# A change to a kernel

A Trainium2 kernel in Tile. Each change is traced through the code before it is run; then its result is given, and at the end why.

## The inputs

From the reference program:

~~~python
D_MODEL = 1024
BATCH = 1
SEQ = 512
DEPTH = 2
N_A = DEPTH // 2
N_B = DEPTH - N_A
HG_HEADS = 8
HG_EXPAND = 128
HG_FDIM = HG_HEADS * HG_EXPAND
HG_HEAD_V = D_MODEL // HG_HEADS
HG_CHUNK = 64
DA_HEADS = 8
DA_HEAD_DIM = D_MODEL // (2 * DA_HEADS)
DA_V_DIM = 2 * DA_HEAD_DIM
DA_QDIM = DA_HEADS * 2 * DA_HEAD_DIM
DA_VDIM_TOTAL = DA_HEADS * DA_V_DIM
Q_BLOCK = 128
REL_BUCKETS = 32
REL_MAX_DIST = 128
D_FF = 2816
CONV_W = 3
EPS = 1e-6
kernel_name = 'yoco_hgrn2_diffattn_convffn'
_drawn_inputs = setup_inputs
def setup_inputs(seed: int = 0) -> dict:
    key = jax.random.key(seed)
    ks = jax.random.split(key, 22)
    def nrm(k, shape, scale):
        return jax.random.normal(k, shape, jnp.float32) * scale
    def gain(k, shape):
        return 1.0 + nrm(k, shape, 0.02)
    D = D_MODEL
    return {
        'x': nrm(ks[0], (BATCH, SEQ, D), 1.0),
        'a_w_in': nrm(ks[1], (N_A, D, 3 * HG_FDIM + HG_HEADS * HG_HEAD_V), D ** -0.5),
        'a_w_out': nrm(ks[2], (N_A, HG_HEADS * HG_HEAD_V, D), (HG_HEADS * HG_HEAD_V) ** -0.5),
        'a_gnorm': gain(ks[3], (N_A, HG_HEADS * HG_HEAD_V)),
        'a_lb_logits': nrm(ks[4], (N_A + 1, HG_FDIM), 0.5),
        'b_w_q': nrm(ks[5], (N_B, D, DA_QDIM), D ** -0.5),
        'b_w_o': nrm(ks[6], (N_B, DA_VDIM_TOTAL, D), DA_VDIM_TOTAL ** -0.5),
        'b_lam_q1': nrm(ks[7], (N_B, DA_HEAD_DIM), 0.1),
        'b_lam_k1': nrm(ks[8], (N_B, DA_HEAD_DIM), 0.1),
        'b_lam_q2': nrm(ks[9], (N_B, DA_HEAD_DIM), 0.1),
        'b_lam_k2': nrm(ks[10], (N_B, DA_HEAD_DIM), 0.1),
        'b_subln': gain(ks[11], (N_B, DA_V_DIM)),
        'kv_norm': gain(ks[12], (D,)),
        'kv_w': nrm(ks[13], (D, DA_QDIM + DA_VDIM_TOTAL), D ** -0.5),
        'rel_table': nrm(ks[14], (REL_BUCKETS, DA_HEADS), 0.5),
        'norm_mix': gain(ks[15], (DEPTH, D)),
        'norm_ffn': gain(ks[16], (DEPTH, D)),
        'ffn_w_up': nrm(ks[17], (DEPTH, D, 2 * D_FF), D ** -0.5),
        'ffn_conv_w': nrm(ks[18], (DEPTH, CONV_W, 2 * D_FF), CONV_W ** -0.5),
        'ffn_conv_b': nrm(ks[19], (DEPTH, 2 * D_FF), 0.02),
        'ffn_w_down': nrm(ks[20], (DEPTH, D_FF, D), D_FF ** -0.5),
        'final_norm': gain(ks[21], (D,)),
    }
def setup_inputs(seed=0):
    import zlib
    import numpy as np
    out = dict(_drawn_inputs(seed))
    spreads = {}
    factors = {'a_gnorm': 4.178,
     'b_lam_k1': 24.272,
     'b_lam_q2': 21.912,
     'b_lam_k2': 33.955,
     'b_subln': 24.53,
     'kv_norm': 4.083,
     'norm_ffn': 2.907,
     'final_norm': 7.537,
     'b_lam_q1': 8.0,
     'ffn_conv_b': 2.777}
    for name, (base, spread) in spreads.items():
        noise = np.random.default_rng([zlib.crc32(name.encode()), seed]).standard_normal(out[name].shape)
        drawn = base * np.exp(spread * noise) if base else spread * noise
        out[name] = __import__('jax').numpy.asarray(drawn.astype(out[name].dtype))
    for name, factor in factors.items():
        out[name] = (out[name] * factor).astype(out[name].dtype)
    return out
~~~

## The kernel

This version passes the check below. Parts that the changes do not touch are left out, as marked.

~~~python
import math
from contextlib import ExitStack
import numpy as np
import concourse.bass as bass
import concourse.tile as tile
from concourse import mybir
from concourse._compat import with_exitstack
F32 = mybir.dt.float32
F32R = mybir.dt.float32r
I32 = mybir.dt.int32
AF = mybir.ActivationFunctionType
ALU = mybir.AluOpType
AX = mybir.AxisListType
PSUM = bass.MemoryType.PSUM
P = 128
T = 512
D = 1024
KD = D // P
NH = 8
# ... lines 20 to 25 stand in the diff
    def enter(self, ctx):
        tc = self.tc
        self.cp = ctx.enter_context(tc.tile_pool(name="const", bufs=1))
        self.wp = ctx.enter_context(tc.tile_pool(name="weights", bufs=3))
# ... lines 30 to 36 stand in the diff
            self.nc.sync.dma_start(t, src)
        return t
    def split(self, x, hi, lo, gain=None):
        nc = self.nc
        if gain is None:
            nc.scalar.copy(hi, x)
            nc.vector.tensor_tensor(lo, x, hi.bitcast(F32), ALU.subtract)
        else:
            nc.scalar.activation(hi, x, AF.Identity, scale=gain)
            nc.vector.scalar_tensor_tensor(lo, x, gain, hi.bitcast(F32), ALU.mult, ALU.subtract)
    def x_split(self, n, g, pool=None):
        pool = pool or self.xp
        g = None if g is None else self.gain(g, n)
        hi = pool.tile([P, T], F32R, tag="xs", name=f"xh{n}", bufs=2 * KD)
        lo = pool.tile([P, T], F32R, tag="xs", name=f"xl{n}", bufs=2 * KD)
        self.split(self.x[n], hi, lo, g)
        return hi, lo
# ... lines 54 to 59 stand in the diff
            self.split(st[:, :width], hi[:, :width], lo[:, :width])
        else:
            for k in range(width // cols):
                c = slice(k * cols, (k + 1) * cols)
                self.split(st[:, c], hi[:, c], lo[:, c], self.gain(gain, k0 + k))
        return hi, lo
    def mm3(self, out, s, m, start, stop):
        mm = self.nc.tensor.matmul
# ... lines 68 to 75 stand in the diff
            j = k - w[2] if len(w) > 2 else k
            c = slice(j * P, (j + 1) * P)
            self.mm3(ps, (hi[:, c], lo[:, c]), xs[k], k == first, k == last)
    def proj_first(self, items, xs, last=KD - 1):
        for ps, w in items:
# ... lines 81 to 86 stand in the diff
            nc.scalar.activation(acc, x, AF.Square)
        else:
            sq = self.sp.tile([P, T], F32, tag="sq", name="sq", bufs=2)
            nc.scalar.activation(sq, x, AF.Square)
            nc.vector.tensor_tensor(acc, acc, sq, ALU.add)
    def rsqrt(self, ms, name):
        v, sp = self.nc.vector, self.sp
        def tmp(dt=F32):
            return sp.tile([P, 4], dt, tag="rs", name=f"rs_{name}", bufs=6)
        i, j = tmp(I32), tmp(I32)
        v.tensor_scalar(i, ms.bitcast(I32), 1, None, ALU.logical_shift_right)
        v.tensor_scalar(j, i, -1.0, float(0x5F3759DF), ALU.mult, ALU.add)
        r = j.bitcast(F32)
        for _ in range(3):
            t, u, rn = tmp(), tmp(), tmp()
            v.scalar_tensor_tensor(t, r, -0.5, ms, ALU.mult, ALU.mult)
            v.tensor_tensor(u, t, r, ALU.mult)
            v.scalar_tensor_tensor(rn, u, 1.5, r, ALU.add, ALU.mult)
            r = rn
# ... lines 106 to 112 stand in the diff
        nc.vector.tensor_scalar(ms, ss[:, 0:4], 1.0 / n, EPS, ALU.mult, ALU.add)
        rc = sp.tile([P, 4], F32, tag="rcol", name=f"rcol_{name}")
        nc.vector.tensor_copy(rc, self.rsqrt(ms, name))
# ... lines 116 to 149 stand in the diff
            om = hp.tile([P, NH], F32, tag="om", name="om")
            s.activation(lb, dl, AF.Sigmoid)
            s.activation(om, dl, AF.Sigmoid, scale=-1.0)
# ... lines 153 to 156 left out
            oacc = hp.tile([P, T], F32, tag="oacc", name="oacc")
            ys = [(hp.tile([P, T], F32R, tag=f"yh{h}", name=f"yh{h}"),
                   hp.tile([P, T], F32R, tag=f"yl{h}", name=f"yl{h}")) for h in range(NH)]
            def big(tag, name, bufs):
# ... lines 161 to 174 stand in the diff
                        c = slice((k % 4) * 256, (k % 4) * 256 + 256)
                        self.mm3(ps[:, :256], (xs[k][0][:, tk], xs[k][1][:, tk]), (hi[:, c], lo[:, c]),
                                 k == 0, k == KD - 1)
                    s.activation(vt[:, j], ps[:, :256], AF.Identity, scale=rc[:, j:j + 1])
                return vt
            def prep(h, f_ps, q_ps):
                tmp = lambda nm: big("tmp", nm, 4)
                fe = tmp("fe")
                v.tensor_tensor(fe, f_ps, rb, ALU.mult)
                sf, sn = tmp("sf"), tmp("sn")
                s.activation(sf, fe, AF.Sigmoid)
                s.activation(sn, fe, AF.Sigmoid, scale=-1.0)
# ... lines 187 to 193 stand in the diff
                s.activation(sq, qe, AF.Sigmoid)
                r1 = hp.tile([P, 10, P], F32, tag="r1", name="r1", bufs=2)
# ... lines 196 to 202 left out
                v.tensor_tensor(r1[:, 8], r1[:, 9], F4[:, 1], ALU.mult)
                suf = hp.tile([P, 2, P], F32, tag="suf", name="suf")
                tot = hp.tile([P, P], F32, tag="tot", name="tot")
# ... lines 206 to 212 stand in the diff
                v.tensor_tensor(k4v[:, 0:2], kv_[:, 0:2], suf, ALU.mult)
                ks[4] = k4
                r2 = hp.tile([P, 7, 32, 4], F32, tag="r2", name="r2", bufs=1)
# ... lines 216 to 225 left out
                v.tensor_tensor(su2[:, 1], t4[:, 2], t4[:, 3], ALU.mult)
# ... lines 227 to 238 stand in the diff
                    v.tensor_tensor(q16v[:, i_], r2[:, ty], bc4(t4[:, 0]), ALU.mult)
                b, tt = 16, tot16
                while b < 128:
                    n = T // (2 * b)
# ... lines 243 to 249 stand in the diff
                    v.tensor_tensor(half(kn)[:, 0], half(ks[b])[:, 0], bcb(tv[:, 1]), ALU.mult)
# ... lines 251 to 254 left out
                far = hp.tile([P, 3, P], F32, tag="far", name="far")
                q128 = qs[128]
                v.tensor_scalar(far[:, 0], q128[:, 256:384], tt[:, 1:2], None, ALU.mult)
                v.tensor_scalar(far[:, 1], q128[:, 384:512], tt[:, 2:3], None, ALU.mult)
                v.tensor_scalar(far[:, 2], far[:, 1], tt[:, 1:2], None, ALU.mult)
# ... lines 260 to 266 stand in the diff
                    row = slice(32 * g, 32 * g + 32)
                    mm(pa[row, c * P:c * P + 80], ks[1][:, st], r1[:, :, 8 * bk:8 * bk + 8],
# ... lines 269 to 275 stand in the diff
                       qs[16][:, 32 * bk + 16:32 * bk + 32], start=True, stop=True, tile_position=(0, 32 * g))
                for u in range(8):
                    c, g = u // 2, u % 2
                    mm(pb[64 * g:64 * g + 32, 64 + c * 32:96 + c * 32], ks[32][:, 64 * u:64 * u + 32],
                       qs[32][:, 64 * u + 32:64 * u + 64], start=True, stop=True, tile_position=(0, 64 * g))
# ... lines 281 to 287 stand in the diff
                mm(ch(pc, 1), ch(k128, 0), far[:, 0], start=True, stop=True)
                mm(ch(pc, 2), ch(k128, 0), far[:, 2], start=True, stop=True)
# ... lines 290 to 294 left out
                sdv = sdt.rearrange("p c (n i) -> p c i n", i=4)
                mk = self.mask
                p1 = pav[:, :, 0:80].rearrange("p c (y n) -> p c y n", y=10)
                m1 = mk[:, 0:80].rearrange("p (y n) -> p y n", y=10)
# ... lines 299 to 312 stand in the diff
                    row = slice(32 * g, 32 * g + 32)
                    s.copy(sct[row, :, 32 * g:32 * g + 32], sdt[row])
                for g in range(2):
                    row = slice(64 * g, 64 * g + 32)
                    s.copy(sct[row, :, 64 * g + 32:64 * g + 64],
                           pb[row, 64:192].rearrange("p (c o) -> p c o", c=4))
                s.copy(sct[0:64, :, 64:128], pb[0:64, 192:448].rearrange("p (c o) -> p c o", c=4))
# ... lines 320 to 326 stand in the diff
                    n0 = (0, 3, 5)
# ... lines 328 to 330 left out
            def gate(h, g_ps):
                ge, sg = big("tmp", "ge", 4), big("tmp", "sg", 4)
                v.tensor_tensor(ge, g_ps, rb, ALU.mult)
                s.activation(sg, ge, AF.Sigmoid)
# ... lines 335 to 376 stand in the diff
                self.proj(ps, w, ys, range(k0, k0 + wd), 0, kt - 1)
            finish(n, ps)
    def ffn(self, layer, xs, acc, on_tile):
        tc, nc, a = self.tc, self.nc, self.a
# ... lines 381 to 392 stand in the diff
                u = us[count % 3]
# ... lines 394 to 401 left out
            def pair(j, pg, pv):
                cg = conv(pg, j)
                s.activation(cg, cg, AF.Silu)
                cv = conv(pv, KF + j)
# ... lines 406 to 477 stand in the diff
                t = ap.tile([P, T], F32, tag=tag, name=tag)
                v.tensor_tensor(t, ps, by, ALU.mult)
                return t
            def values(qt):
# ... lines 482 to 488 stand in the diff
                        c = slice((k % 4) * 256, (k % 4) * 256 + 256)
                        self.mm3(ps[:, :256], (xkv[k][0][:, tk], xkv[k][1][:, tk]), (hi[:, c], lo[:, c]),
                                 k == 0, k == KD - 1)
                    s.activation(vt[:, j], ps[:, :256], AF.Identity, scale=rc[:, j:j + 1])
# ... lines 493 to 574 stand in the diff
    with ExitStack() as ctx:
# ... lines 576 to 583 stand in the diff
            def on_tile(n):
                if g is not None:
# ... lines 586 to 600 stand in the diff
        t.ffn(0, xs, acc, nxt[2])
        if stop == "x2":
            return dump()
        xs, acc, nxt = nxt[0], nxt[1], stage(4)
# ... lines 605 to 607 left out
        xs, acc, nxt = nxt[0], nxt[1], stage(None)
# ... lines 609 to 619 stand in the diff
    k, n = w.shape
    return np.ascontiguousarray(w.reshape(k // P, P, n // P, P).transpose(2, 1, 0, 3).reshape(n // P, P, k))
# ... lines 622 to 641 left out
    rel = 128 - (np.arange(384) - 127)
# ... lines 643 to 646 left out
    hot = np.zeros((32, 384), np.float32)
# ... lines 648 to 651 left out
    neg = np.broadcast_to(np.where(rel >= 0, 0, -1e30).astype(np.float32), (NH, 384))
    return hot, np.ascontiguousarray(neg)
def pack(i):
    hot, neg = t5_buckets()
# ... lines 656 to 659 left out
    d = {
        "x_t": np.ascontiguousarray(i["x"][0].T).reshape(KD, P, T),
        "w_fqg": fqg,
        "w_i": by_quarter(iv),
# ... lines 664 to 674 stand in the diff
        "w_down": np.stack([by_tile(w) for w in i["ffn_w_down"]]),
# ... lines 676 to 685 stand in the diff
def kernel(**inputs):
# ... lines 687 to 698 left out
~~~

## The check

Each version is built for the chip and then run in the instruction-level simulator with its race detector on. The run must end, and the outputs must be finite and agree with the reference within bounds. A version can fail by a data race, a semaphore race, a deadlock, NaN or inf, wrong values, a read of memory that it has not written, or a refusal by the build. The simulator fills memory that was never written with NaN and refuses most reads of bytes that still belong to an earlier tile. Tile gives a tile its slot at its first write; tiles of one tag take their slots in the order in which the code first writes them, while other ready work may be reordered; a deadlock over slots is found when the kernel is built. The race detector takes semaphore waits and drains, with what follows from them, as order. Queue order serves between TensorE's matmuls and transposes, except in the row-tile case below; on another engine it does not order a compute instruction's write after an earlier compute instruction's read, whatever the distance. It also counts as data races, when nothing orders them, two engines on one PSUM bank and 32-partition quadrant, reads included; two matmuls from different row tiles of one tiling mode into one bank and quadrant; and two Pool instructions in which different Q7 cores both read or both write the same 16 partitions, the cores being counted from each operand's start partition. A wait on an engine's compute instruction covers its earlier compute instructions. Most reads of SBUF or PSUM bytes last written under another tensor's name are refused, padding included.

## Change 1, to the kernel above

~~~diff
--- before.py
+++ after.py
@@ -20,6 +20,7 @@
 DFF = 2816
 KF = DFF // P
 EPS = 1e-6
+KB, QB = 6, 3
 class Trunk:
     def __init__(self, tc, a, o):
         self.tc, self.nc, self.a, self.o = tc, tc.nc, a, o
@@ -30,7 +31,6 @@
         self.xp = ctx.enter_context(tc.tile_pool(name="xsplit", bufs=2 * KD))
         self.sp = ctx.enter_context(tc.tile_pool(name="small", bufs=2))
         self.dp = ctx.enter_context(tc.tile_pool(name="scratch", bufs=1, space=bass.MemoryType.DRAM))
-        self.ps = ctx.enter_context(tc.tile_pool(name="psum", bufs=1, space=PSUM))
     def const(self, shape, name, src=None, dt=F32):
         t = self.cp.tile(shape, dt, tag=name, name=name)
         if src is not None:
@@ -54,6 +54,8 @@
     def weights(self, src, width=1024, gain=None, k0=0, cols=P):
         st = self.wp.tile([P, 1024], F32, tag="wst", name="wst", bufs=3)
         self.nc.sync.dma_start(st[:, :width], src)
+        return self.weight_parts(st, width, gain, k0, cols)
+    def weight_parts(self, st, width=1024, gain=None, k0=0, cols=P):
         hi = self.wp.tile([P, 1024], F32R, tag="whi", name="whi")
         lo = self.wp.tile([P, 1024], F32R, tag="wlo", name="wlo")
         if gain is None:
@@ -68,8 +70,12 @@
         mm(out, s[0], m[0], start=start, stop=False)
         mm(out, s[0], m[1], start=False, stop=False)
         mm(out, s[1], m[0], start=False, stop=stop)
-    def bank(self, tag, bufs):
-        return self.ps.tile([P, T], F32, tag=tag, name=tag, bufs=bufs)
+    def banks(self, ctx, name, **tags):
+        self.ps = ctx.enter_context(self.tc.tile_pool(name=f"ps_{name}", bufs=1, space=PSUM, reuse_waits="tile"))
+        self.tags = tags
+    def bank(self, tag="mm"):
+        n, size = self.tags[tag]
+        return self.ps.tile([P, size * T], F32, tag=tag, name=tag, bufs=n)
     def proj(self, ps, w, xs, ks, first=0, last=KD - 1):
         hi, lo = w[0], w[1]
         for k in ks:
@@ -81,6 +87,10 @@
             self.proj(ps, w, xs, range(last))
         for ps, w in items:
             self.proj(ps, w, xs, [last])
+    def proj_across(self, items, xs):
+        for k in range(KD):
+            for ps, w in items:
+                self.proj(ps, w, xs, [k])
     def sq_add(self, acc, x, first):
         nc = self.nc
         if first:
@@ -106,7 +116,7 @@
         return r
     def rstd(self, acc, name, n=D):
         nc, sp = self.nc, self.sp
-        ss = self.bank("mm", 4)
+        ss = self.bank("mm")
         for c in range(4):
             nc.tensor.matmul(ss[:, c:c + 1], acc[:, c * P:(c + 1) * P], self.ones[:, 0:1], start=True, stop=True)
         ms = sp.tile([P, 4], F32, tag="rms", name=f"rms_{name}")
@@ -116,34 +126,44 @@
         dg = sp.tile([P, 4, P], F32, tag="rdiag", name=f"rdiag_{name}", bufs=1)
         for c in range(4):
             nc.vector.tensor_scalar(dg[:, c], self.ident, rc[:, c:c + 1], None, ALU.mult)
-        rb_ps = self.bank("mm", 4)
+        rb_ps = self.bank("mm")
         nc.tensor.matmul(rb_ps, self.ones, dg.rearrange("p c t -> p (c t)"), start=True, stop=True)
         rb = sp.tile([P, T], F32, tag="rbc", name=f"rbc_{name}")
         nc.scalar.copy(rb, rb_ps)
-        return rb, rc
+        return rb, rc, rb_ps
     def setup(self):
         nc, a = self.nc, self.a
-        self.ident = self.const([P, P], "ident", a["c_ident"])
+        self.gains = self.cp.tile([P, 7, KD], F32, tag="gains", name="gains")
+        nc.scalar.dma_start(self.gains, a["gains"])
+        self.x = [self.const([P, T], f"x{n}") for n in range(KD)]
         self.ones = self.const([P, P], "ones")
         nc.gpsimd.memset(self.ones, 1.0)
-        self.eps = self.const([P, 1], "eps")
-        nc.gpsimd.memset(self.eps, EPS)
-        self.gains = self.const([P, 7, KD], "gains", a["gains"])
-        self.mask = self.const([P, 144], "mask", a["c_mask"], I32)
-        self.lbl = self.const([P, 2, NH], "lbl", a["lb"])
-        self.x = [self.const([P, T], f"x{n}") for n in range(KD)]
-        self.cw = self.const([P, 2, 3, 2 * KF], "cw", a["conv_w"])
-        self.cb = self.const([P, 2, 2 * KF], "cb", a["conv_b"])
-        self.subg = self.const([P, 1], "subg", a["subln"])
-        self.bias_vector()
+    def setup_rest(self):
+        nc, a = self.nc, self.a
+        pk = self.cp.tile([P, 497], F32, tag="pack", name="pack")
+        nc.scalar.dma_start(pk, a["pack"])
+        self.ident = pk[:, 0:128]
+        self.lbl = pk[:, 128:144].rearrange("p (r h) -> p r h", r=2)
+        self.cw = pk[:, 144:408].rearrange("p (l i n) -> p l i n", l=2, i=3)
+        self.cb = pk[:, 408:496].rearrange("p (l n) -> p l n", l=2)
+        self.subg = pk[:, 496:497]
+        self.mask = self.cp.tile([P, 144], I32, tag="mask", name="mask")
+        nc.scalar.dma_start(self.mask, a["c_mask"])
     def gain(self, which, n):
         return self.gains[:, which, n:n + 1]
-    def hgrn(self, xs, acc, on_tile):
+    def hgrn(self, start, xs, acc, on_tile):
         tc, nc, a, sp = self.tc, self.nc, self.a, self.sp
         v, s = nc.vector, nc.scalar
         with ExitStack() as ctx:
             hp = ctx.enter_context(tc.tile_pool(name="hgrn", bufs=1))
-            rb, rc = self.rstd(acc, "n0")
+            self.banks(ctx, "hgrn", mm=(4, 1), at=(4, 1))
+            f_w, q_w = start
+            f_ps, q_ps = self.bank(), self.bank()
+            self.proj_across([(f_ps, f_w), (q_ps, q_w)], xs)
+            self.setup_rest()
+            for n in range(KD):
+                self.sq_add(acc, self.x[n], n == 0)
+            rb, rc, _ = self.rstd(acc, "n0")
             dl = hp.tile([P, NH], F32, tag="dl", name="dl")
             v.tensor_tensor(dl, self.lbl[:, 0], self.lbl[:, 1], ALU.subtract)
             lb = hp.tile([P, NH], F32, tag="lb", name="lb")
@@ -161,14 +181,14 @@
                 return hp.tile([P, T], F32, tag=tag, name=name, bufs=bufs)
             def project(n):
                 w = self.weights(a["w_fqg"][n])
-                ps = self.bank("mm", 4)
+                ps = self.bank("mm")
                 self.proj(ps, w, xs, range(KD))
                 return ps
             def values(qt):
                 ws = [self.weights(a["w_i"][qt, hf]) for hf in range(2)]
                 vt = hp.tile([P, 4, 256], F32, tag="vt", name="vt", bufs=2)
                 for j in range(4):
-                    ps = self.bank("mm", 4)
+                    ps = self.bank("mm")
                     tk = slice(j * P, (j + 1) * P)
                     for k in range(KD):
                         hi, lo = ws[k // 4]
@@ -187,7 +207,7 @@
                 F = big("F", "F", 1)
                 v.tensor_scalar(F, sf, om[:, h:h + 1], lb[:, h:h + 1], ALU.mult, ALU.add)
                 ks = {}
-                ks[1] = big("K", "k1", 5)
+                ks[1] = big("K", "k1", KB)
                 v.tensor_scalar(ks[1], sn, om[:, h:h + 1], None, ALU.mult)
                 qe, sq = tmp("qe"), tmp("sq_")
                 v.tensor_tensor(qe, q_ps, rb, ALU.mult)
@@ -206,7 +226,7 @@
                 v.tensor_tensor(suf[:, 1], F4[:, 2], F4[:, 3], ALU.mult)
                 v.tensor_tensor(suf[:, 0], F4[:, 1], suf[:, 1], ALU.mult)
                 v.tensor_tensor(tot, F4[:, 0], suf[:, 0], ALU.mult)
-                k4 = big("K", "k4", 5)
+                k4 = big("K", "k4", KB)
                 kv_, k4v = by4(ks[1]), by4(k4)
                 s.copy(k4v[:, 3], kv_[:, 3])
                 v.tensor_tensor(k4v[:, 2], kv_[:, 2], F4[:, 3], ALU.mult)
@@ -227,12 +247,12 @@
                 v.tensor_tensor(su2[:, 0], t4[:, 1], su2[:, 1], ALU.mult)
                 v.tensor_tensor(tot16, t4[:, 0], su2[:, 0], ALU.mult)
                 by16 = lambda t: t.rearrange("p (n i o) -> p i n o", i=4, o=4)
-                k16 = big("K", "k16", 5)
+                k16 = big("K", "k16", KB)
                 s.copy(by16(k16)[:, 3], by16(k4)[:, 3])
                 v.tensor_tensor(by16(k16)[:, 2], by16(k4)[:, 2], bc4(t4[:, 3]), ALU.mult)
                 v.tensor_tensor(by16(k16)[:, 0:2], by16(k4)[:, 0:2], bc4(su2), ALU.mult)
                 ks[16] = k16
-                qs = {16: big("Q", "q16", 3)}
+                qs = {16: big("Q", "q16", QB)}
                 q16v = by16(qs[16])
                 s.copy(q16v[:, 0], r2[:, 0])
                 for i_, ty in ((1, 1), (2, 4), (3, 6)):
@@ -243,7 +263,7 @@
                     tv = tt.rearrange("p (n h) -> p h n", h=2)
                     half = lambda t: t.rearrange("p (n h o) -> p h n o", h=2, o=b)
                     bcb = lambda t: t.unsqueeze(2).broadcast_to([P, n, b])
-                    qn, kn = big("Q", f"q{2 * b}", 3), big("K", f"k{2 * b}", 5)
+                    qn, kn = big("Q", f"q{2 * b}", QB), big("K", f"k{2 * b}", KB)
                     s.copy(half(qn)[:, 0], half(qs[b])[:, 0])
                     v.tensor_tensor(half(qn)[:, 1], half(qs[b])[:, 1], bcb(tv[:, 0]), ALU.mult)
                     s.copy(half(kn)[:, 1], half(ks[b])[:, 1])
@@ -260,7 +280,7 @@
                 return r1, r2, qs, ks, far
             def intra(h, vt, r1, r2, qs, ks, far):
                 mm = nc.tensor.matmul
-                pa = self.bank("at", 4)
+                pa = self.bank("at")
                 for bk in range(16):
                     c, g = bk // 4, bk % 4
                     st = slice(32 * bk, 32 * bk + 32)
@@ -269,7 +289,7 @@
                        start=True, stop=True, tile_position=(0, 32 * g))
                     mm(pa[row, c * P + 80:c * P + 128], ks[4][:, st], r2[:, 1:7, 2 * bk:2 * bk + 2, :],
                        start=True, stop=True, tile_position=(0, 32 * g))
-                pb = self.bank("at", 4)
+                pb = self.bank("at")
                 for bk in range(16):
                     c, g = bk // 4, bk % 4
                     mm(pb[32 * g:32 * g + 32, c * 16:c * 16 + 16], ks[16][:, 32 * bk:32 * bk + 32],
@@ -281,7 +301,7 @@
                 for c in range(4):
                     mm(pb[0:64, 192 + c * 64:256 + c * 64], ks[64][:, P * c:P * c + 64],
                        qs[64][:, P * c + 64:P * c + 128], start=True, stop=True, tile_position=(0, 0))
-                pc, pd = self.bank("at", 4), self.bank("at", 4)
+                pc, pd = self.bank("at"), self.bank("at")
                 ch = lambda t, c: t[:, c * P:(c + 1) * P]
                 q128, k128 = qs[128], ks[128]
                 mm(ch(pc, 0), ch(k128, 0), ch(q128, 1), start=True, stop=True)
@@ -299,14 +319,17 @@
                 p2 = pav[:, :, 80:128].rearrange("p c (y n o) -> p c y n o", y=6, o=4)
                 m2 = mk[:, 80:128].rearrange("p (y n o) -> p y n o", y=6, o=4)
                 sd16 = sdt.rearrange("p c (n i o) -> p c i n o", i=4, o=4)
-                for c in range(4):
-                    v.copy_predicated(sdv[:, c], m1[:, 0:4], p1[:, c, 0:4])
-                    v.copy_predicated(sdv[:, c, 1:4], m1[:, 4:9:2], p1[:, c, 4:9:2])
-                    v.copy_predicated(sdv[:, c, 2:4], m1[:, 5:8:2], p1[:, c, 5:8:2])
-                    v.copy_predicated(sdv[:, c, 3], m1[:, 9], p1[:, c, 9])
-                    v.copy_predicated(sd16[:, c, 1:4], m2[:, 0:3], p2[:, c, 0:3])
-                    v.copy_predicated(sd16[:, c, 2:4], m2[:, 3:5], p2[:, c, 3:5])
-                    v.copy_predicated(sd16[:, c, 3], m2[:, 5], p2[:, c, 5])
+                def put(dst, m, src):
+                    m = m.unsqueeze(1).broadcast_to([P, 4] + list(m.shape)[1:])
+                    v.copy_predicated(dst, m, src)
+                put(sdv[:, :, 0:4], m1[:, 0:4], p1[:, :, 0:4])
+                put(sdv[:, :, 1:4], m1[:, 4:9:2], p1[:, :, 4:9:2])
+                put(sdv[:, :, 2:4], m1[:, 5:8:2], p1[:, :, 5:8:2])
+                put(sdv[:, :, 3], m1[:, 9], p1[:, :, 9])
+                for n in range(2):
+                    put(sd16[:, :, 1:4, n], m2[:, 0:3, n], p2[:, :, 0:3, n])
+                    put(sd16[:, :, 2:4, n], m2[:, 3:5, n], p2[:, :, 3:5, n])
+                    put(sd16[:, :, 3, n], m2[:, 5, n], p2[:, :, 5, n])
                 m16 = mk[:, 128:144].unsqueeze(1).broadcast_to([P, 4, 16])
                 v.copy_predicated(sdt[:, :, 16:32], m16, pb[:, 0:64].rearrange("p (c o) -> p c o", c=4))
                 for g in range(4):
@@ -320,7 +343,7 @@
                 sco = hp.tile([P, 6, P], F32, tag="sco", name="sco")
                 v.tensor_copy(sco[:, 0:4], pc.rearrange("p (c o) -> p c o", c=4))
                 s.copy(sco[:, 4:6], pd[:, 0:256].rearrange("p (c o) -> p c o", c=2))
-                po = self.bank("at", 4)
+                po = self.bank("at")
                 vh = lambda j: vt[:, j, (h % 2) * P:(h % 2 + 1) * P]
                 for j in range(4):
                     mm(ch(po, j), vh(j), sct[:, j], start=True, stop=(j == 0))
@@ -335,42 +358,58 @@
                 gg = big("gg", "gg", 2)
                 v.tensor_tensor(gg, ge, sg, ALU.mult)
                 return gg
-            def readout(h, po, gg):
+            def keep(h, po):
+                o = big("o", "o", 2)
+                self.sq_add(oacc, po, h == 0)
+                s.copy(o, po)
+                return o
+            def readout(h, o, gg):
                 y = big("tmp", "y", 4)
-                self.sq_add(oacc, po, h == 0)
-                v.scalar_tensor_tensor(y, po, self.gain(6, h), gg, ALU.mult, ALU.mult)
+                v.scalar_tensor_tensor(y, o, self.gain(6, h), gg, ALU.mult, ALU.mult)
                 self.split(y, *ys[h])
+            vt, pr, o = {}, {}, {}
             for h in range(NH):
-                f_ps = project(3 * h)
-                q_ps = project(3 * h + 1)
-                pr = prep(h, f_ps, q_ps)
+                if h:
+                    f_ps, q_ps = project(3 * h), project(3 * h + 1)
+                pr[h] = prep(h, f_ps, q_ps)
                 if h % 2 == 0:
-                    vt = values(h // 2)
-                g_ps = project(3 * h + 2)
-                gg = gate(h, g_ps)
-                po = intra(h, vt, *pr)
-                readout(h, po, gg)
-            rb2, _ = self.rstd(oacc, "o")
+                    vt[h // 2] = values(h // 2)
+                if h:
+                    o[h - 1] = keep(h - 1, intra(h - 1, vt[(h - 1) // 2], *pr.pop(h - 1)))
+                if h > 1:
+                    readout(h - 2, o[h - 2], gate(h - 2, project(3 * h - 4)))
+                if h == 2:
+                    self.bias_vector()
+            gg = [gate(h, project(3 * h + 2)) for h in (NH - 2, NH - 1)]
+            readout(NH - 2, o[NH - 2], gg[0])
+            o[NH - 1] = keep(NH - 1, intra(NH - 1, vt[3], *pr.pop(NH - 1)))
+            readout(NH - 1, o[NH - 1], gg[1])
+            memo = []
+            def rb2():
+                if not memo:
+                    memo.append(self.rstd(oacc, "o")[0])
+                return memo[0]
             self.residual(a["w_ao"], ys, KD, on_tile, rb2, True)
-    def residual(self, w_src, ys, kt, on_tile, rb=None, late=False):
-        nc, v = self.nc, self.nc.vector
+    def residual(self, w_src, ys, kt, on_tile, rb=None, late=False, extra=()):
+        v = self.nc.vector
         def finish(n, ps):
             if rb is not None:
                 t = self.sp.tile([P, T], F32, tag="res", name="res", bufs=1)
-                v.tensor_tensor(t, ps, rb, ALU.mult)
+                v.tensor_tensor(t, ps, rb(), ALU.mult)
                 v.tensor_tensor(self.x[n], self.x[n], t, ALU.add)
             else:
                 v.tensor_tensor(self.x[n], self.x[n], ps, ALU.add)
             on_tile(n)
         n0 = 0
         if late:
-            n0 = 3
-            items = [(self.bank("mm", 4), self.weights(w_src[n])) for n in range(n0)]
+            banks = [self.bank() for _ in range(self.tags["mm"][0] - 1)] + list(extra)
+            n0 = min(len(banks), 3)
+            items = [(banks[n], self.weights(w_src[n])) for n in range(n0)]
             self.proj_first(items, ys, kt - 1)
             for n in range(n0):
                 finish(n, items[n][0])
         for n in range(n0, KD):
-            ps = self.bank("mm", 4)
+            ps = self.bank()
             for k0 in range(0, kt, 8):
                 wd = min(8, kt - k0)
                 w = self.weights(w_src[n, :, k0 * P:(k0 + wd) * P], wd * P) + (k0,)
@@ -381,12 +420,13 @@
         v, s = nc.vector, nc.scalar
         with ExitStack() as ctx:
             fp = ctx.enter_context(tc.tile_pool(name=f"ffn{layer}", bufs=1, reuse_waits="tile"))
+            self.banks(ctx, f"ffn{layer}", mm=(8, 1))
             us = [fp.tile([P, T + 2], F32, tag=f"u{i}", name=f"u{i}") for i in range(3)]
             for u in us:
                 nc.gpsimd.memset(u[:, 0:2], 0.0)
             hid = [(fp.tile([P, T], F32R, tag=f"hh{j}", name=f"hh{j}"),
                     fp.tile([P, T], F32R, tag=f"hl{j}", name=f"hl{j}")) for j in range(KF)]
-            rb, _ = self.rstd(acc, f"f{layer}")
+            rb, _, _ = self.rstd(acc, f"f{layer}")
             count = 0
             def conv(ps, n):
                 nonlocal count
@@ -406,72 +446,69 @@
                 v.tensor_tensor(cv, cv, cg, ALU.mult)
                 self.split(cv, *hid[j])
             up = a["w_up"][layer]
-            first = [(self.bank("mm", 4), self.weights(up[n])) for n in range(3)]
+            first = [(self.bank("mm"), self.weights(up[n])) for n in range(3)]
             self.proj_first(first, xs)
-            ps3 = self.bank("mm", 4)
+            ps3 = self.bank("mm")
             self.proj(ps3, self.weights(up[3]), xs, range(KD))
             pair(0, first[0][0], first[1][0])
             pair(1, first[2][0], ps3)
             for j in range(2, KF):
                 pp = []
                 for n in (2 * j, 2 * j + 1):
-                    ps = self.bank("mm", 4)
+                    ps = self.bank("mm")
                     self.proj(ps, self.weights(up[n]), xs, range(KD))
                     pp.append(ps)
                 pair(j, *pp)
             self.residual(a["w_down"][layer], hid, KF, on_tile)
     def bias_vector(self):
-        with self.tc.tile_pool(name="bias", bufs=1) as bp:
-            self._bias_vector(bp)
-    def _bias_vector(self, bp):
         nc, a = self.nc, self.a
-        def tmp(shape, name, src=None):
-            t = bp.tile(shape, F32, tag=name, name=name)
-            if src is not None:
-                nc.sync.dma_start(t, src)
-            return t
-        tab = tmp([32, NH], "tab", a["rel_table"])
-        hot = tmp([32, 384], "hot", a["c_hot"])
-        neg = tmp([NH, 384], "neg", a["c_neg"])
-        ps = self.bank("at", 4)
-        nc.tensor.matmul(ps[:NH, :384], tab, hot, start=True, stop=True)
-        u = tmp([NH, 384], "bvec")
-        nc.vector.tensor_tensor(u, ps[:NH, :384], neg, ALU.add)
+        tab = self.sp.tile([P, T], F32, tag="sq", name="btab", bufs=2)
+        nc.scalar.dma_start(tab[0:32, 0:NH + 384], a["rel"])
+        u = self.sp.tile([P, T], F32, tag="sq", name="bvec", bufs=2)
+        nc.scalar.dma_start(u[0:NH, 0:384], a["c_neg"])
+        ps = self.bank("at")
+        nc.tensor.matmul(ps[:NH, :384], tab[0:32, 0:NH], tab[0:32, NH:NH + 384], start=True, stop=True)
+        nc.vector.tensor_tensor(u[0:NH, 0:384], u[0:NH, 0:384], ps[:NH, :384], ALU.add)
         self.bdram = self.dp.tile([NH, 384], F32, tag="bdram", name="bdram")
-        nc.sync.dma_start(self.bdram, u)
-        lm = tmp([64, 4], "lam", a["lam"])
-        pr = tmp([64, 2], "lamp")
-        nc.vector.tensor_tensor(pr, lm[:, 0:4:2], lm[:, 1:4:2], ALU.mult)
-        pl = self.bank("at", 4)
-        nc.tensor.matmul(pl[:, 0:2], self.ones[0:64, :], pr, start=True, stop=True)
-        e = tmp([P, 2], "lame")
-        nc.scalar.activation(e, pl[:, 0:2], AF.Exp)
-        self.lam = self.const([P, 2, 4], "lamc")
-        nc.gpsimd.memset(self.lam[:, 0], 1.0)
-        d = tmp([P, 1], "lamd")
-        nc.vector.tensor_tensor(d, e[:, 1:2], e[:, 0:1], ALU.subtract)
-        for i in range(4):
-            nc.vector.tensor_scalar(self.lam[:, 1, i:i + 1], d, -LAMBDA_INIT, None, ALU.add)
+        nc.sync.dma_start(self.bdram, u[0:NH, 0:384])
     def attention(self, xkv, acc, on_tile):
         tc, nc, a = self.tc, self.nc, self.a
         v, s = nc.vector, nc.scalar
         mm = nc.tensor.matmul
         with ExitStack() as ctx:
             ap = ctx.enter_context(tc.tile_pool(name="attn", bufs=2, reuse_waits="tile"))
-            rb, rc = self.rstd(acc, "n1")
-            rbq = ap.tile([P, T], F32, tag="rbq", name="rbq", bufs=1)
-            v.tensor_scalar(rbq, rb, 0.125, None, ALU.mult)
-            nb = ap.tile([P, NH, 256], F32, tag="nb", name="nb", bufs=1)
+            self.banks(ctx, "attn", mm=(2, 1), sc=(2, 2), ot=(2, 1))
             anti = ap.tile([P, P], F32, tag="anti", name="anti", bufs=1)
             nc.sync.dma_start(anti, a["c_anti"])
-            for h0 in range(0, NH, 2):
-                hk = ap.tile([P, 2, 256], F32, tag="hk", name="hk", bufs=2)
+            nb = ap.tile([P, NH, 256], F32, tag="nb", name="nb", bufs=1)
+            def bias(h0):
+                hk = ap.tile([P, 2, 256], F32, tag="pm", name="hk")
                 for i in range(2):
                     row = self.bdram[h0 + i, 0:256]
                     nc.sync.dma_start(hk[:, i], bass.AP(row.tensor, row.offset, [[1, P], [1, 256]]))
-                pb = self.bank("at", 4)
+                pb = self.bank("ot")
                 mm(pb, anti, hk.rearrange("p i x -> p (i x)"), start=True, stop=True)
                 s.copy(nb[:, h0:h0 + 2].rearrange("p i x -> p (i x)"), pb)
+            def minus_lambda():
+                lm = ap.tile([64, 4], F32, tag="lm", name="lm", bufs=1)
+                nc.sync.dma_start(lm, a["lam"])
+                pr = ap.tile([64, 2], F32, tag="lmp", name="lmp", bufs=1)
+                v.tensor_tensor(pr, lm[:, 0:4:2], lm[:, 1:4:2], ALU.mult)
+                pl = self.bank("ot")
+                mm(pl[:, 0:2], self.ones[0:64, :], pr, start=True, stop=True)
+                e = ap.tile([P, 2], F32, tag="lme", name="lme", bufs=1)
+                s.activation(e, pl[:, 0:2], AF.Exp)
+                d = ap.tile([P, 1], F32, tag="lmd", name="lmd", bufs=1)
+                v.tensor_tensor(d, e[:, 1:2], e[:, 0:1], ALU.subtract)
+                lam = ap.tile([P, 1], F32, tag="lam", name="lam", bufs=1)
+                v.tensor_scalar(lam, d, -LAMBDA_INIT, None, ALU.add)
+                return lam
+            kq_w = [self.weights(a["w_kq"][n], gain=2 + n) for n in range(2)]
+            items = [(self.bank(), w) for w in kq_w]
+            self.proj_first(items, xkv)
+            rb, rc, _ = self.rstd(acc, "n1")
+            rbq = ap.tile([P, T], F32, tag="rbq", name="rbq", bufs=1)
+            v.tensor_scalar(rbq, rb, -0.125, None, ALU.mult)
             ys = [(ap.tile([P, T], F32R, tag=f"yh{h}", name=f"yh{h}", bufs=1),
                    ap.tile([P, T], F32R, tag=f"yl{h}", name=f"yl{h}", bufs=1)) for h in range(NH)]
             def evac(ps, by, tag):
@@ -482,7 +519,7 @@
                 ws = [self.weights(a["w_v"][qt, hf], gain=2, k0=4 * hf, cols=256) for hf in range(2)]
                 vt = ap.tile([P, 4, 256], F32, tag="vt", name="vt")
                 for j in range(4):
-                    ps = self.bank("mm", 4)
+                    ps = self.bank()
                     tk = slice(j * P, (j + 1) * P)
                     for k in range(KD):
                         hi, lo = ws[k // 4]
@@ -493,82 +530,76 @@
                 return vt
             def head(h, kt, qt, vt):
                 sums = ap.tile([P, 2, 4], F32, tag="sums", name="sums")
-                coef = ap.tile([P, 2, 4], F32, tag="coef", name="coef")
-                po = self.bank("at", 4)
+                r0 = ap.tile([P, 4], F32, tag="r0", name="r0")
+                po = self.bank("ot")
+                ms = ap.tile([P, 4], F32, tag="oms", name="oms")
                 for i in range(4):
                     n = (i + 1) * P
-                    near = slice(max(0, n - 256), n)
-                    nw = near.stop - near.start
-                    p = []
+                    far = max(0, n - 256)
+                    sc = self.bank("sc").rearrange("p (c x) -> p c x", c=2)
                     for c in range(2):
                         row = slice(64 * c, 64 * c + 64)
-                        sc = self.bank("at", 4)
-                        mm(sc[:, :n], qt[row, i * P:(i + 1) * P], kt[row, 0:n], start=True, stop=True)
-                        st = ap.tile([P, 4], F32, tag="stat", name="stat", bufs=4)
-                        init = -3e38
-                        if near.start:
-                            v.tensor_reduce(st[:, 0:1], sc[:, 0:near.start], AX.X, ALU.max)
-                            init = st[:, 0:1]
-                        sn = ap.tile([P, 256], F32, tag="sn", name="sn", bufs=2)
-                        v.tensor_tensor_reduce(sn[:, :nw], sc[:, near], nb[:, h, 256 - nw:], 1.0, init,
-                                               ALU.add, ALU.max, st[:, 1:2])
-                        v.tensor_scalar(st[:, 2:3], st[:, 1:2], -1.0, None, ALU.mult)
-                        pt = ap.tile([P, T], F32, tag="p", name="p", bufs=4)
-                        if near.start:
-                            s.activation(pt[:, 0:near.start], sc[:, 0:near.start], AF.Exp, bias=st[:, 2:3],
-                                         accum_out=st[:, 3:4])
-                            s.activation(pt[:, near], sn[:, :nw], AF.Exp, bias=st[:, 2:3], accum_out=st[:, 0:1])
-                            v.tensor_tensor(sums[:, c, i:i + 1], st[:, 0:1], st[:, 3:4], ALU.add)
-                        else:
-                            s.activation(pt[:, near], sn[:, :nw], AF.Exp, bias=st[:, 2:3],
-                                         accum_out=sums[:, c, i:i + 1])
-                        p.append(pt)
-                    v.reciprocal(coef[:, :, i], sums[:, :, i])
-                    v.tensor_tensor(coef[:, 1, i:i + 1], coef[:, 1, i:i + 1], self.lam[:, 1, i:i + 1], ALU.mult)
-                    t = ap.tile([P, T], F32, tag="pm", name="pm", bufs=2)
-                    v.tensor_scalar(t[:, :n], p[1][:, :n], coef[:, 1, i:i + 1], None, ALU.mult)
-                    at = ap.tile([P, T], F32, tag="attn", name="attn", bufs=2)
-                    v.scalar_tensor_tensor(at[:, :n], p[0][:, :n], coef[:, 0, i:i + 1], t[:, :n], ALU.mult, ALU.add)
-                    pt_ = self.bank("at", 4)
+                        mm(sc[:, c, :n], qt[row, i * P:(i + 1) * P], kt[row, 0:n], start=True, stop=True)
+                    st = ap.tile([P, 2, 2], F32, tag="stat", name="stat", bufs=4)
+                    if far:
+                        v.tensor_reduce(st[:, :, 0], sc[:, :, 0:far], AX.X, ALU.min)
+                    pt = ap.tile([P, 2, T], F32, tag="p", name="p", bufs=2)
+                    for c in range(2):
+                        v.tensor_tensor_reduce(sc[:, c, far:n], sc[:, c, far:n], nb[:, h, 256 - n + far:], 1.0,
+                                               st[:, c, 0:1] if far else 3e38, ALU.add, ALU.min, st[:, c, 1:2])
+                        s.activation(pt[:, c, :n], sc[:, c, :n], AF.Exp, bias=st[:, c, 1:2], scale=-1.0,
+                                     accum_out=sums[:, c, i:i + 1])
+                    r1 = ap.tile([P, 2], F32, tag="r1", name="r1", bufs=4)
+                    v.reciprocal(r1[:, 0:1], sums[:, 1, i:i + 1])
+                    v.scalar_tensor_tensor(r1[:, 1:2], sums[:, 0, i:i + 1], r1[:, 0:1], lam, ALU.mult, ALU.mult)
+                    at = ap.tile([P, T], F32, tag="pm", name="at")
+                    v.scalar_tensor_tensor(at[:, :n], pt[:, 1, :n], r1[:, 1:2], pt[:, 0, :n], ALU.mult, ALU.add)
+                    tp = self.bank("ot")
                     for j in range(i + 1):
-                        nc.tensor.transpose(pt_[:, j * P:(j + 1) * P], at[:, j * P:(j + 1) * P], self.ident)
-                    aT = ap.tile([P, T], F32, tag="aT", name="aT", bufs=2)
-                    s.copy(aT[:, :n], pt_[:, :n])
+                        nc.tensor.transpose(tp[:, j * P:(j + 1) * P], at[:, j * P:(j + 1) * P], self.ident)
+                    aT = ap.tile([P, T], F32, tag="aT", name="aT")
+                    s.copy(aT[:, :n], tp[:, :n])
+                    oi = slice(i * P, (i + 1) * P)
                     for j in range(i + 1):
-                        mm(po[:, i * P:(i + 1) * P], aT[:, j * P:(j + 1) * P],
+                        mm(po[:, oi], aT[:, j * P:(j + 1) * P],
                            vt[:, j, (h % 2) * P:(h % 2 + 1) * P], start=(j == 0), stop=(j == i))
-                sq = self.sp.tile([P, T], F32, tag="sq", name="sq", bufs=2)
-                s.activation(sq, po, AF.Square)
-                ms = ap.tile([P, 4], F32, tag="oms", name="oms")
-                v.tensor_reduce(ms, sq.rearrange("p (i x) -> p i x", i=4), AX.X, ALU.add)
+                    v.reciprocal(r0[:, i:i + 1], sums[:, 0, i:i + 1])
+                    sq = self.sp.tile([P, T], F32, tag="sq", name="sq", bufs=2)
+                    s.activation(sq[:, :P], po[:, oi], AF.Square, scale=r0[:, i:i + 1], accum_out=ms[:, i:i + 1])
                 me = ap.tile([P, 4], F32, tag="ome", name="ome")
                 v.tensor_scalar(me, ms, 1.0 / P, EPS, ALU.mult, ALU.add)
-                r = self.rsqrt(me, "o")
+                r = ap.tile([P, 4], F32, tag="or", name="or")
+                v.tensor_tensor(r, r0, self.rsqrt(me, "o"), ALU.mult)
                 on = ap.tile([P, T], F32, tag="on", name="on")
                 for i in range(4):
-                    c = slice(i * P, (i + 1) * P)
-                    s.activation(on[:, c], po[:, c], AF.Identity, scale=r[:, i:i + 1])
-                pt_ = self.bank("at", 4)
+                    oi = slice(i * P, (i + 1) * P)
+                    s.activation(on[:, oi], po[:, oi], AF.Identity, scale=r[:, i:i + 1])
+                tp = self.bank("ot")
                 for i in range(4):
-                    c = slice(i * P, (i + 1) * P)
-                    nc.tensor.transpose(pt_[:, c], on[:, c], self.ident)
-                self.split(pt_, *ys[h], self.subg2)
-            first = [(self.bank("mm", 4), self.weights(a["w_kq"][0], gain=2))]
-            self.proj_first(first, xkv)
+                    oi = slice(i * P, (i + 1) * P)
+                    nc.tensor.transpose(tp[:, oi], on[:, oi], self.ident)
+                self.split(tp, *ys[h], self.subg2)
             for h in range(NH):
-                if h == 0:
-                    kp = first[0][0]
+                if h:
+                    kp = self.bank()
+                    self.proj(kp, self.weights(a["w_kq"][2 * h], gain=2), xkv, range(KD))
+                    qp = self.bank()
+                    self.proj(qp, self.weights(a["w_kq"][2 * h + 1], gain=3), xkv, range(KD))
                 else:
-                    kp = self.bank("mm", 4)
-                    self.proj(kp, self.weights(a["w_kq"][2 * h], gain=2), xkv, range(KD))
-                kt = evac(kp, rb, "kt")
-                qp = self.bank("mm", 4)
-                self.proj(qp, self.weights(a["w_kq"][2 * h + 1], gain=3), xkv, range(KD))
-                qt = evac(qp, rbq, "qt")
+                    kp, qp = items[0][0], items[1][0]
+                kt, qt = evac(kp, rb, "kt"), evac(qp, rbq, "qt")
                 if h % 2 == 0:
                     vt = values(h // 2)
+                if h == 0:
+                    lam = minus_lambda()
+                    for h0 in range(0, NH, 2):
+                        bias(h0)
                 head(h, kt, qt, vt)
-            self.residual(a["w_o"], ys, KD, on_tile, None, True)
+            extra = []
+            for _ in range(2):
+                b2 = self.bank("sc")
+                extra += [b2[:, 0:T], b2[:, T:2 * T]]
+            self.residual(a["w_o"], ys, KD, on_tile, None, True, extra)
 LAMBDA_INIT = 0.8 - 0.6 * math.exp(-0.3 * 1)
 def build(tc, a, o, stop=None):
     nc = tc.nc
@@ -576,8 +607,6 @@
         t = Trunk(tc, a, o)
         t.enter(ctx)
         t.setup()
-        t.subg2 = t.const([P, 1], "subg2")
-        nc.vector.tensor_scalar(t.subg2, t.subg, 1.0 - LAMBDA_INIT, None, ALU.mult)
         def stage(g):
             acc = t.sp.tile([P, T], F32, tag="acc", name="acc")
             xs = []
@@ -586,15 +615,22 @@
                     xs.append(t.x_split(n, None if g == "plain" else g))
                 t.sq_add(acc, t.x[n], n == 0)
             return xs, acc, on_tile
-        xs, acc, on_tile = stage(0)
+        xs, acc, _ = stage(0)
+        raw = []
         for n in range(KD):
             nc.sync.dma_start(t.x[n], a["x_t"][n])
-            on_tile(n)
+            xs.append(t.x_split(n, 0))
+            if n in (0, 3):
+                w = t.wp.tile([P, 1024], F32, tag="wst", name="wst", bufs=3)
+                nc.sync.dma_start(w, a["w_fqg"][len(raw)])
+                raw.append(t.weight_parts(w))
         def dump():
             for n in range(KD):
                 nc.sync.dma_start(o["out_t"][n], t.x[n])
         nxt = stage(1)
-        t.hgrn(xs, acc, nxt[2])
+        t.hgrn(raw, xs, acc, nxt[2])
+        t.subg2 = t.const([P, 1], "subg2")
+        nc.vector.tensor_scalar(t.subg2, t.subg, 1.0 - LAMBDA_INIT, None, ALU.mult)
         if stop == "x1":
             return dump()
         xs, acc, nxt = nxt[0], nxt[1], stage("plain")
@@ -609,11 +645,17 @@
         t.ffn(1, xs, acc, nxt[2])
         if stop == "x4":
             return dump()
-        rb, _ = t.rstd(nxt[1], "fin")
+        t.banks(ctx, "end", mm=(2, 1))
+        rb, _, rb_ps = t.rstd(nxt[1], "fin")
         for n in range(KD):
-            y = t.sp.tile([P, T], F32, tag="sq", name="fin")
-            nc.vector.scalar_tensor_tensor(y, t.x[n], t.gain(5, n), rb, ALU.mult, ALU.mult)
-            nc.sync.dma_start(o["out_t"][n], y)
+            y = t.xp.tile([P, T], F32, tag="xs", name="fin", bufs=2 * KD)
+            if n in (2, 5):
+                g = t.xp.tile([P, T], F32, tag="xs", name="fing", bufs=2 * KD)
+                nc.scalar.activation(g, t.x[n], AF.Identity, scale=t.gain(5, n))
+                nc.gpsimd.tensor_tensor(y, g, rb, ALU.mult)
+            else:
+                nc.vector.scalar_tensor_tensor(y, t.x[n], t.gain(5, n), rb_ps, ALU.mult, ALU.mult)
+            (nc.sync if n % 2 else nc.scalar).dma_start(o["out_t"][n], y)
 def columns(vec):
     return np.ascontiguousarray(vec.reshape(-1, P).T)
 def by_tile(w):
@@ -664,11 +706,12 @@
         "w_ao": by_tile(i["a_w_out"][0]),
         "gains": np.stack([columns(t) for t in (i["norm_mix"][0], i["norm_ffn"][0], i["kv_norm"], i["norm_mix"][1],
                                                 i["norm_ffn"][1], i["final_norm"], i["a_gnorm"][0])], 1),
-        "lb": np.stack([columns(i["a_lb_logits"][0]), columns(i["a_lb_logits"][1])], 1),
-        "conv_w": np.ascontiguousarray(i["ffn_conv_w"].reshape(2, 3, 2 * KF, P).transpose(3, 0, 1, 2)),
-        "conv_b": np.ascontiguousarray(i["ffn_conv_b"].reshape(2, 2 * KF, P).transpose(2, 0, 1)),
-        "subln": i["b_subln"][0].reshape(P, 1),
-        "rel_table": i["rel_table"],
+        "pack": np.concatenate([
+            np.eye(P, dtype=np.float32), columns(i["a_lb_logits"][0]), columns(i["a_lb_logits"][1]),
+            i["ffn_conv_w"].reshape(2, 3, 2 * KF, P).transpose(3, 0, 1, 2).reshape(P, -1),
+            i["ffn_conv_b"].reshape(2, 2 * KF, P).transpose(2, 0, 1).reshape(P, -1),
+            i["b_subln"][0].reshape(P, 1)], 1),
+        "rel": np.concatenate([i["rel_table"], hot], 1),
         "lam": np.stack([i[k][0] for k in ("b_lam_q1", "b_lam_k1", "b_lam_q2", "b_lam_k2")], 1),
         "w_up": np.stack([by_tile(w).reshape(2, KF, P, D).transpose(1, 0, 2, 3).reshape(2 * KF, P, D)
                           for w in i["ffn_w_up"]]),
@@ -676,10 +719,8 @@
         "w_kq": np.stack([by_tile(i["kv_w"][:, :D]), by_tile(i["b_w_q"][0])], 1).reshape(16, P, D),
         "w_v": by_quarter(i["kv_w"][:, D:]),
         "w_o": by_tile(i["b_w_o"][0]),
-        "c_hot": hot,
         "c_neg": neg,
-        "c_anti": np.ascontiguousarray(np.eye(P, dtype=np.float32)[::-1]),
-        "c_ident": np.eye(P, dtype=np.float32),
+        "c_anti": np.ascontiguousarray(-np.eye(P, dtype=np.float32)[::-1]),
         "c_mask": score_mask(),
     }
     return d
~~~

### Trace

1. The hunks, in the order of the diff.
 - Constants `KB, QB = 6, 3`. The whole-kernel PSUM pool goes. `weights` is divided into a load and `weight_parts`.
 - `banks` opens a PSUM pool per phase, with tags given as (count, size in banks). `bank(tag)` draws from it. `proj_across` is new. `rstd` takes tag `mm` twice and also returns `rb_ps`.
 - `setup` loads the gains. `setup_rest` loads `pack` (497 columns) and `mask`.
 - hgrn: banks `mm=(4,1), at=(4,1)`; head 0 is projected before `rstd`; K goes from 5 to 6 buffers; masked copies are merged over c; the head loop is skewed by one or two; tag `o` is added; `rb2` becomes lazy.
 - `residual`: a variable number of late banks, plus `extra`.
 - ffn: banks `mm=(8,1)`. `bias_vector` uses tag `sq`.
 - attention: banks `mm=(2,1), sc=(2,2), ot=(2,1)`; negated scores; the k and q projections of head 0 are issued before `rstd`; normalisation is deferred.
 - build and end: a new load order, pool `end` with `mm=(2,1)`, outputs in tag `xs`, and packed inputs.

2. PSUM space per phase. hgrn has 4 + 4 = 8 banks, ffn has 8, attention has 2 + 2*2 + 2 = 8, and end has 2. Each of the first three pools is entered on the phase's own `ExitStack`, so it is closed before the next opens. The Trainium skill gives 8 banks of 2 KiB per partition, so the totals fit. A matmul into `sc[:, c, :n]` stays inside one 512-column half.

3. Packed constants. 128 + 16 + 2*3*44 = 264 + 88 + 1 gives 497. The offsets 128, 144, 408 and 496 match `pack`. `ident` is first read in `rstd`, and `lbl` after it; both reads follow `self.setup_rest()`. `subg2` is now computed after hgrn and read in attention. These close.

4. Start of hgrn. `raw` takes `w_fqg[0]` and `w_fqg[1]`, the f and q of head 0, at n = 0 and n = 3. Two of the three `whi`/`wlo` slots are held. `xs` has 8 hi and 8 lo tiles in 16 slots. In hgrn, `f_ps` and `q_ps` take two of the four `mm` slots. `rstd` then takes `ss` and `rb_ps`, the other two. The evacuation of `f_ps` needs `rb`, and two free slots are enough for it. This closes because `mm` is 4 here.

5. The skewed loop. Does prep(1) before intra(0) make a cycle? Head 0 uses K for k1, k4, k16, k32, k64 and k128, six tiles in six slots. Head 1's k1 waits for intra(0)'s matmuls on `ks[1]`. Those need only head 0's tiles, `vt` and `at`, so other ready work can pass. Q has four tiles in three slots: q128 waits for the pb matmuls on `qs[16]`, which need k16 and an `at` bank. The `tmp` tiles of head 1 that wait on K hold nothing that intra(0) needs. `F`, `r2` and `far` give the same direction. No cycle is visible.

6. Masked copies. `put(sdv[:, :, 1:4], m1[:, 4:9:2], p1[:, :, 4:9:2])` has shapes [P,4,3,8] throughout. The pair for `sd16[..., n]` is [P,4,3,4] for n = 0 and 1. Each later copy overwrites the same positions as before.

7. Late residual in hgrn. Three banks are taken from `mm`, then finish(0) calls `rb2()`. `ss` takes the fourth slot; its reader, the `tensor_scalar` into `ms`, needs nothing from the three. `rb_ps` takes that slot after it. This is 3 + 1 = 4, so it closes, with one slot serving both in turn.

8. ffn. `rstd` comes first with eight `mm` slots free. It closes.

9. `bias_vector`. `btab` and `bvec` occupy both `sq` slots until the store of `u`. The matmul and the add need only an `at` bank, so later `sq` users merely wait.

10. Attention start. The lines in order are `items = [(self.bank(), w) for w in kq_w]`, `self.proj_first(items, xkv)`, `rb, rc, _ = self.rstd(acc, "n1")`. `self.bank()` defaults to tag `mm`, which has two slots. `proj_first` first writes kp (slot 0) and qp (slot 1). `rstd` then runs `ss = self.bank("mm")` and writes it with a matmul, as the third tile of the tag.

11. Can a slot come free for `ss`? kp is read only by `evac(kp, rb, "kt")`, and qp only by `evac(qp, rbq, "qt")`. `evac` is `v.tensor_tensor(t, ps, by, ALU.mult)`, with `by` equal to `rb` or `rbq`. `rbq` is computed from `rb`. `rb` is `nc.scalar.copy(rb, rb_ps)`; `rb_ps` is the product of `ones` and `dg`, `dg` comes from `rc`, `rc` from `ms`, and `ms` from `ss[:, 0:4]`. So `ss` needs kp or qp released, and both releases need `ss`.

12. Does reordering escape? Tiles of one tag are first written in code order, so `ss` cannot be placed before kp or qp. `acc` is already complete, but that does not supply a bank. Tags `sc` and `ot` have free banks, yet `rstd` names `mm` explicitly. The same pattern in hgrn (step 4) lives only by its four slots. The cycle is closed on every schedule.

13. Rest of attention. Scores carry -0.125 and `c_anti` is negated, so masked entries are +1e30. The minimum equals minus the maximum score, and `scale=-1.0` with that bias gives exp(score - max). `at` is p0 + p1*sum0*lam/sum1, that is sum0 times the old value. `r0` restores it in both the square and `r`. The near slice `256 - n + far` is 128, 0, 0, 0 for i = 0..3. The arithmetic closes.

14. Late residual in attention. One `mm` bank plus the two halves of the first `sc` tile give n0 = 3. The second `sc` tile is never written, so it takes no slot.

15. End. `ss` and `rb_ps` fit in two slots with nothing else held. The Pool multiply reads `g` and `rb`, both in SBUF, as the Trainium skill's ban on GpSimd access to PSUM requires. The DVE operation has a single PSUM input.

16. Weighing. No build refusal shows in the printed lines, and the SBUF total cannot be formed because pool lines are missing. The only fault found is the cycle of steps 10 to 12: two `mm` slots are held by kp and qp while `rstd` asks for a third to make the factor that evacuates them. It is certain and would be met while the kernel is being built. The forecast is a deadlock over PSUM slots.

Verdict before the run: it deadlocks (chance of passing: 4 in 100).

### Result

The version deadlocked.

~~~text
DeadlockException: Deadlock detected!
Tile mm_5996 (needed by I-5997, InstMatmult from kernel.py::121) is waiting for a slot of tag 'mm' (without tag= or offset=, a tile's tag is its name) of pool 'ps_attn' (bufs=2); all of that tag's slots are held by mm_5946, mm_5947.
Tile whi_6415 (needed by I-6417, InstActivation from kernel.py::45) is waiting for a slot of tag 'whi' (without tag= or offset=, a tile's tag is its name) of pool 'weights' (bufs=3); all of that tag's slots are held by whi_6060, whi_6072, whi_6370.
Tile wst_6699 (needed by I-6700, InstDMACopy from kernel.py::56) is waiting for a slot of tag 'wst' (without tag= or offset=, a tile's tag is its name) of pool 'weights' (bufs=3); all of that tag's slots are held by wst_6413, wst_6606, wst_6651.
If the tiles on a line above must be live at the same time, raise bufs= for their tag or give some of them another tag.
  line 735, in kernel: with tile.TileContext(nc) as tc:
~~~

## Trying a fix

Steps 10 to 12 found this fault. `mm_5996`, the waiting third tile, is `ss` in `rstd`; `mm_5946` and `mm_5947` are kp and qp, which hold both `mm` slots of `ps_attn`. The `whi` and `wst` lines are weights queued behind that cycle. `rstd` needs a bank outside `mm`; `ot` has two unheld ones there.

~~~diff
--- before.py
+++ after.py
@@ -115,7 +115,7 @@
             r = rn
         return r
-    def rstd(self, acc, name, n=D):
+    def rstd(self, acc, name, n=D, tag="mm"):
         nc, sp = self.nc, self.sp
-        ss = self.bank("mm")
+        ss = self.bank(tag)
         for c in range(4):
             nc.tensor.matmul(ss[:, c:c + 1], acc[:, c * P:(c + 1) * P], self.ones[:, 0:1], start=True, stop=True)
@@ -127,5 +127,5 @@
         for c in range(4):
             nc.vector.tensor_scalar(dg[:, c], self.ident, rc[:, c:c + 1], None, ALU.mult)
-        rb_ps = self.bank("mm")
+        rb_ps = self.bank(tag)
         nc.tensor.matmul(rb_ps, self.ones, dg.rearrange("p c t -> p (c t)"), start=True, stop=True)
         rb = sp.tile([P, T], F32, tag="rbc", name=f"rbc_{name}")
@@ -507,5 +507,5 @@
             items = [(self.bank(), w) for w in kq_w]
             self.proj_first(items, xkv)
-            rb, rc, _ = self.rstd(acc, "n1")
+            rb, rc, _ = self.rstd(acc, "n1", tag="ot")
             rbq = ap.tile([P, T], F32, tag="rbq", name="rbq", bufs=1)
             v.tensor_scalar(rbq, rb, -0.125, None, ALU.mult)
~~~

With `ot`, `ss` and `rb_ps` find two free slots while kp and qp keep `mm`. Both are released by the reads into `ms` and `rb`, which need nothing from later `ot` tiles, so `minus_lambda`, `bias` and `head` follow. PSUM stays at 8 banks and the other phases keep `mm`. The remaining risk is a fault that the deadlock hid: a race, or wrong values in the rewritten attention. Chance of passing: 85 in 100.

The patched version passed the check.

The run confirms that drawing `ss` and `rb_ps` from `ot` breaks the cycle, and that the rest of the change passes the check with it; the patched version was not run on a chip. The patch cures the fault. It gives up a little freedom: the first `pl` and `pb` tiles now queue for `ot` slots behind `rstd`'s two. The printed code shows no other call of `rstd` short of a slot.

## Why change 1 failed

The deciding rule stands under "The check": a tile takes its slot at its first write, and tiles of one tag are first written in code order. Scheduling therefore cannot pass `ss` ahead of kp and qp.

In the kernel before the change, attention's `rstd` ran ahead of its first projection and `mm` had four slots, so no unevacuated projection of that phase stood in its way.

On a chip. The build stops while the instructions are being ordered, so no program exists and nothing reaches a chip.

The trace in hindsight. Steps 10 to 12 decided it, and their account of the cycle holds. Step 12 is false in "lives only by its four slots": three would do, since `ss` is released once `ms` is computed, before `rb_ps` is written, as step 7 itself reuses one slot. Step 9 is also inexact in holding both `sq` slots until the store of `u`: `btab` is last read by the matmul, so only `bvec` holds its slot until the store. The six K buffers and three Q buffers, the merged masked copies, the `sq` reuse, the negated scores and the two-slot end pool of steps 5, 6, 9, 13 and 15 all stand unchanged in the patched version, which passed with them together; no run tested one alone. Step 16 left the SBUF total open for want of pool lines; the passing build answers that.

To carry over. When a change moves projections ahead of the statistic that scales them, or shrinks the PSUM tag both use, count the slots the unevacuated projections hold and check that the statistic's own bank does not come from the same full tag.
